# A change to a kernel

A Trainium2 kernel in raw Bass. Each change is traced through the code before it is run; then its result is given, and at the end why.

## The inputs

From the reference program:

~~~python
D_MODEL = 1024
BATCH = 1
SEQ = 512
DEPTH = 2
CHUNK = 64
N_META = 16
N_A_LAYERS = DEPTH // 2
N_B_LAYERS = DEPTH - N_A_LAYERS
CONV_W = 3
HEAD_DIM = 64
N_HEADS = D_MODEL // (2 * HEAD_DIM)
ROT_DIM = HEAD_DIM // 4
ROPE_THETA = 500000.0
Q_BLOCK = 128
N_GROUPS = 4
EXPERTS_PER_GROUP = 8
N_EXPERTS = N_GROUPS * EXPERTS_PER_GROUP
TOP_K = 2
D_EXPERT = 512
ROW_BLOCK = 128
EPS = 1e-6
kernel_name = "yoco_shortconv_diffattn_hiermoe"
_drawn_inputs = setup_inputs
def setup_inputs(seed: int = 0) -> dict:
    key = jax.random.key(seed)
    ks = jax.random.split(key, 24)
    d, f, e = D_MODEL, D_EXPERT, N_EXPERTS
    nrm = lambda k, shp, s: jax.random.normal(k, shp, jnp.float32) * s
    gain = lambda k, shp: 1.0 + 0.02 * jax.random.normal(k, shp, jnp.float32)
    return {
        "x": jax.random.normal(ks[0], (BATCH, SEQ, d), jnp.float32),
        "meta_tokens": nrm(ks[1], (N_META, d), 1.0),
        "a_norm": gain(ks[2], (N_A_LAYERS, d)),
        "a_w_in": nrm(ks[3], (N_A_LAYERS, d, 3 * d), d ** -0.5),
        "a_conv": nrm(ks[4], (N_A_LAYERS, CONV_W, d), CONV_W ** -0.5),
        "a_w_out": nrm(ks[5], (N_A_LAYERS, d, d), d ** -0.5),
        "kv_norm": gain(ks[6], (d,)),
        "w_kv": nrm(ks[7], (d, 2 * d), d ** -0.5),
        "b_norm": gain(ks[8], (N_B_LAYERS, d)),
        "b_w_q": nrm(ks[9], (N_B_LAYERS, d, d), d ** -0.5),
        "b_lambda": nrm(ks[10], (N_B_LAYERS, 4, HEAD_DIM), 0.1),
        "b_subln": gain(ks[11], (N_B_LAYERS, 2 * HEAD_DIM)),
        "b_w_out": nrm(ks[12], (N_B_LAYERS, d, d), d ** -0.5),
        "ffn_norm": gain(ks[13], (DEPTH, d)),
        "r_group": nrm(ks[14], (DEPTH, d, N_GROUPS), d ** -0.5),
        "r_group_b": nrm(ks[15], (DEPTH, N_GROUPS), 0.01),
        "r_expert": nrm(ks[16], (DEPTH, d, e), d ** -0.5),
        "r_expert_b": nrm(ks[17], (DEPTH, e), 0.01),
        "e_gate": nrm(ks[18], (DEPTH, e, d, f), d ** -0.5),
        "e_up": nrm(ks[19], (DEPTH, e, d, f), d ** -0.5),
        "e_down": nrm(ks[20], (DEPTH, e, f, d), f ** -0.5),
        "final_norm": gain(ks[21], (d,)),
    }
def setup_inputs(seed=0):
    import zlib
    import numpy as np
    out = dict(_drawn_inputs(seed))
    spreads = {}
    factors = {'b_norm': 3.684,
     'b_subln': 4.117,
     'r_group_b': 8.0,
     'r_expert_b': 3.019,
     'final_norm': 2.749}
    for name, (base, spread) in spreads.items():
        noise = np.random.default_rng([zlib.crc32(name.encode()), seed]).standard_normal(out[name].shape)
        drawn = base * np.exp(spread * noise) if base else spread * noise
        out[name] = __import__('jax').numpy.asarray(drawn.astype(out[name].dtype))
    for name, factor in factors.items():
        out[name] = (out[name] * factor).astype(out[name].dtype)
    return out
~~~

## The kernel

This version passes the check below. Parts that the changes do not touch are left out, as marked.

~~~python
import math
from contextlib import ExitStack
# ... lines 3 to 8 stand in the diff
ACT = mybir.ActivationFunctionType
AX = mybir.AxisListType.X
P = 128
D = 1024
KC = D // P
SEQ, META = 512, 16
NX = SEQ // P
LEN = SEQ + META
HALF = LEN // 2
W = 512
FE = 512
FC = FE // P
G, EPG = 4, 8
E = G * EPG
HD, NH = 64, 8
# ... lines 24 to 26 left out
C = 64
NBLK = -(-LEN // C)
SPREAD = 1024
EMPTY = 4 * SPREAD
DH = D // 2
MAXMORE = 16
# ... lines 33 to 45 stand in the diff
for _name, _n in (("ident", P), ("upper", P), ("ones", P), ("iota", E), ("iota100", EPG),
                  ("more", (NBLK - 1) * E), ("cos", 5 * ROT), ("sin", 5 * ROT), ("row", 10), ("slot", C), ("half", 1), ("head", 1), ("eps", 1), ("minus_half", NH)):
# ... lines 48 to 50 left out
def rows(t):
    return P if t < NX else META
def cols(t):
    return (META + t * P, META + (t + 1) * P) if t < NX else (0, META)
class Tally:
    def __init__(self, eng, sem):
        self.eng, self.sem, self.n = eng, sem, 0
    def order(self, ins):
        ins.then_inc(self.sem, 1)
        self.n += 1
        self.eng.wait_ge(self.sem, self.n)
def build(nc, x, meta_tokens, a_norm, a_w_in, a_conv, a_w_out, kv_norm, w_kv, b_norm, b_w_q, b_lambda, b_subln,
          b_w_out, ffn_norm, r_group, r_group_b, r_expert, r_expert_b, e_gate, e_up, e_down, final_norm, table, out):
    with ExitStack() as ctx:
        def sb(name, shape, dt=F32):
            return ctx.enter_context(nc.sbuf_tensor(name, shape, dt))
        def sem(name):
            return ctx.enter_context(nc.semaphore(name))
        hn_dram = [nc.dram_tensor(f"hn_rows{l}", [(LEN, SEQ)[l], D], F32).ap() for l in range(2)]
# ... lines 70 to 79 stand in the diff
        gain = sb("gain", [P, 5, KC])
        block_gain = sb("block_gain", [P, 2, KC])
        conv = sb("conv", [P, 3 * KC])
        wr = sb("wr", [P, 2, KC, G + E])
        rbias = sb("rbias", [P, 2, G + E])
# ... lines 85 to 88 left out
        gate = sb("gate", [P, 2, NX + 1])
# ... lines 90 to 99 left out
        actT = act17[:, :].rearrange("p (k n) -> p k n", k=KC)
# ... lines 101 to 110 left out
        before = act17[:, 1024:1216].rearrange("p (c n) -> p c n", n=E)
# ... lines 112 to 118 left out
        kT = arena[:, 0:KC * LEN].rearrange("p (k n) -> p k n", k=KC)
        V = arena[:, KC * LEN:KC * LEN + 5 * D].rearrange("p (t n) -> p t n", n=D)
        third = arena[:, KC * LEN + 5 * D:]
        actT2 = third.rearrange("p (k n) -> p k n", k=KC)
        more_w = arena[:, 0:3 * UNIT].rearrange("p (u n) -> p u n", u=3)
        tail = arena[:, 3 * UNIT:]
        src_more = tail[:, 0:(NBLK - 1) * E].bitcast(U32)
        dst_more = tail[:, 256:256 + (NBLK - 1) * E].bitcast(U32)
        row_of = tail[:, 512:832].rearrange("p (c n) -> p c n", n=E)
# ... lines 128 to 134 stand in the diff
        va = KC * LEN
# ... lines 136 to 141 stand in the diff
        q_pad = h[:, NX, 0:4 * P].rearrange("p (b c n) -> p b c n", b=2, c=2)
        final_gain = knat[:, :, :].rearrange("p b n -> p (b n)")
# ... lines 144 to 152 left out
        ps = ctx.enter_context(nc.psum_tensor("ps", [P, 8, W], F32))
        flat = ps[:, :, :].rearrange("p b n -> p (b n)")
# ... lines 155 to 157 left out
        ring_landed = [sem(f"ring_landed{s}") for s in range(RING)]
        unit_used = sem("unit_used")
# ... lines 160 to 165 stand in the diff
        rstd_ready = sem("rstd_ready")
        turned = [sem(f"turned{n}") for n in range(4)]
        turned_out = [sem(f"turned_out{n}") for n in range(4)]
        in_done, c_copied, u_taken, b_taken = sem("in_done"), sem("c_copied"), sem("u_taken"), sem("b_taken")
# ... lines 170 to 199 left out
        scores_done, max_ready, exp_done = sem("scores_done"), sem("max_ready"), sem("exp_done")
# ... lines 201 to 203 left out
        o_turned, oT_copied = sem("o_turned"), sem("oT_copied")
        final_landed, final_ready = sem("final_landed"), sem("final_ready")
        stored = [sem(f"stored{b}") for b in range(2)]
        block = ctx.enter_context(nc.Block())
# ... lines 208 to 216 stand in the diff
            return META + P * (i + 1)
        def score_view(n):
            i = STEPS[n][0]
# ... lines 220 to 230 stand in the diff
            eng.wait_ge(more_known, layer + 1)
            return eng.value_load(n_more_i[0:1, 0:1], min_val=0, max_val=MAXMORE)
        @block.sync
        def _(sp):
            free_at = {}
            def unit(n, src, **k):
                if n >= RING:
# ... lines 238 to 243 stand in the diff
            for t in range(1, NX):
# ... lines 245 to 247 left out
            for f in range(2):
                for s, part in enumerate((1, 2, 0)):
# ... lines 250 to 256 stand in the diff
                    sp.dma_start(dst.rearrange("p (k n) -> p k n", k=FC), w.rearrange("(f p) n -> p f n", p=P)).then_inc(landing, 16)
                else:
                    sp.dma_start(dst.rearrange("p (a m) -> p a m", a=2),
                                 w.rearrange("(a p c) n -> p a (c n)", a=2, c=KC // 2)).then_inc(landing, 16)
            def experts(layer):
# ... lines 262 to 269 stand in the diff
                                sp.wait_ge(unit_used, q * 6 + (U_MOE[layer] - 6 + 3 * u + done[part]))
                            expert_load(layer, part, bass.ds(q * 2 + u, 1), ring[:, n % RING, :], ring_landed[n % RING])
                            free_at[n % RING] = U_MOE[layer] + 3 * (E - 2 + u) + done[part]
# ... lines 273 to 276 left out
                with sp.If(more > 0):
                    sp.wait_ge(more_steps[layer], MORE_STEPS)
# ... lines 279 to 285 stand in the diff
            wkv = w_kv.rearrange("(p k) n -> p k n", k=KC)
            for f in range(4):
# ... lines 288 to 300 stand in the diff
            for t in range(NX):
# ... lines 302 to 306 left out
        def _(pool):
            def alone():
                pool.sem_inc(passed, 1)
# ... lines 310 to 379 left out
            pool.wait_ge(proj_done, len(JOBS))
            nc.gpsimd.memset(metaT, 0.0).then_inc(pads_clear, 1)
            nc.gpsimd.memset(q_pad, 0.0).then_inc(pads_clear, 1)
            pool.wait_ge(pads_clear, 2)
            pool.wait_ge(rot_copied, len(ROT_JOBS))
            for n, (i, hh) in enumerate(STEPS):
# ... lines 386 to 392 stand in the diff
                    root_heads(n // NH - 1)
            pool.wait_ge(q_padded, 2 * len(STEPS))
            root_heads(NX - 1)
            moe(1)
        @block.scalar
        def _(act):
            step = Tally(act, act_step)
            for i, g in enumerate((ffn_norm[0], kv_norm, ffn_norm[1], b_norm[0])):
                act.dma_start(gain[:, 1 + i, :], g.rearrange("(p k) -> p k", k=KC)).then_inc(param_landed, 16)
# ... lines 402 to 418 left out
            def norm_tile(phase, t):
                r = rows(t)
                if t >= 2:
                    act.wait_ge(turned[phase], t - 1)
                    if phase in (1, 3):
                        act.wait_ge(hn_stored[(phase - 1) // 2][t % 2], 16 * (t // 2))
# ... lines 425 to 442 stand in the diff
                    act.wait_ge(shifted, 2 * layer + k + 1)
                    e_view = (cand[:, 0:tiles_of(layer), 0:G], rv[:, 3, 0:tiles_of(layer)])[k]
                    nc.scalar.activation(e_view, e_view, ACT.Exp).then_inc(exped, 1)
                def pair(q, first):
                    for u in range(2):
                        base = U_MOE[layer] + 3 * u
                        act.wait_ge(unit_used, q * 6 + base + 2)
                        nc.scalar.activation(silu[:, u, :], ps[:, 2 + u, 0:FE // 2], ACT.Silu).then_inc(silu_ready, 1)
                        act.wait_ge(hidden_turned, E * layer + q * 2 + u + 1)
                        nc.scalar.copy(hT[:, u, :], ps[:, 4 + u, 0:FE // 2]).then_inc(hT_ready, 1)
                        act.wait_ge(unit_used, q * 6 + base + 3)
                        if not first:
                            act.wait_ge(scattered[layer][u], q * 16)
                        nc.scalar.copy(y_out[:, u, :], ps[:, 6 + u, :]).then_inc(y_ready, 1)
                pair(0, True)
                with act.Fori(1, PAIRS) as q:
                    pair(q, False)
                more = load_more(act, layer)
                with act.If(more > 0):
                    act.wait_ge(scattered[layer][0], 16 * PAIRS)
                    with act.Fori(0, more) as b:
                        act.wait_ge(more_up[layer], b + 1)
                        nc.scalar.activation(silu[:, 0, :], ps[:, 2, 0:FE // 2], ACT.Silu).then_inc(more_silu[layer], 1)
                        act.wait_ge(more_h_turned[layer], b + 1)
                        nc.scalar.copy(hT[:, 0, :], ps[:, 4, 0:FE // 2]).then_inc(more_hT[layer], 1)
                        act.wait_ge(more_down[layer], b + 2)
# ... lines 469 to 477 stand in the diff
            for p, (kind, f, t) in enumerate(JOBS):
                r = rows(t)
                act.wait_ge(proj_done, p + 1)
                if kind == "v":
                    if f == 0 and t == NX:
                        act.wait_ge(v_cleared, 1)
                    dst = V[0:r, t, f * W:(f + 1) * W]
                else:
                    n = ROT_JOBS.index(p)
                    if n >= 2:
# ... lines 488 to 493 stand in the diff
                if n >= 2:
# ... lines 495 to 497 left out
                nc.scalar.copy(probT[n % 2][:, 0:(i + 1) * P], flat[:, 4 * W:4 * W + (i + 1) * P]).then_inc(aT_copied, 1)
                nc.scalar.copy(metaT[0:META, n % 2, :], flat[0:META, 5 * W:5 * W + P]).then_inc(aT_copied, 1)
            def copy_o(i):
# ... lines 501 to 503 left out
                nc.scalar.copy(nat[:, i % 2, :], flat[:, 6 * W:8 * W]).then_inc(o_copied, 1)
# ... lines 505 to 510 left out
            for n, (i, hh) in enumerate(STEPS):
# ... lines 512 to 516 left out
                for c in range(2):
                    act.wait_ge(max_ready, 2 * n + c + 1)
                    nc.scalar.activation(prob[:, n % 3, c, 0:keys(i)], s[:, c, :], ACT.Exp, bias=small[:, 4 + 2 * (n % 2) + c:5 + 2 * (n % 2) + c],
# ... lines 520 to 528 stand in the diff
                if t >= 2:
                    act.wait_ge(stored[t % 2], 16 * (t // 2))
                root_mean_square(4, t)
# ... lines 532 to 585 stand in the diff
                pe.wait_ge(turned_out[1 + 2 * layer], t + 1)
                a = cols(t)[0]
                for k in range(KC):
                    last = mm(ps[0:r, 2, t * (G + E):(t + 1) * (G + E)], actT[:, k, a:a + r], wr[:, layer, k, :],
                              start=(k == 0), stop=(k == KC - 1))
                last.then_inc(logits_done, 1)
            def gate_up(b, pair_w):
                for k in range(KC):
                    a, c = divmod(k, KC // 2)
                    x = xT[:, b, (2 * c + a) * C:(2 * c + a + 1) * C]
                    for f in range(2):
                        w = pair_w[:, :, k * FE + f * FE // 2:k * FE + (f + 1) * FE // 2]
                        last = mm(ps[f * C:(f + 1) * C, 2 + b, :].rearrange("p (g n) -> p g n", g=2), x, w, start=(k == 0), stop=(k == KC - 1))
# ... lines 599 to 604 left out
            def turn_hidden(b):
                pe.sem_inc(passed, 1)
                for c in range(2):
                    last = nc.tensor.transpose(ps[:, 4 + b, c * P:(c + 1) * P], hidden[:, b, c * P:(c + 1) * P], ident)
                return last
            def down(b, w):
                for f in range(FC):
                    a, c = divmod(f, 2)
                    for o in range(2):
                        last = mm(ps[o * C:(o + 1) * C, 6 + b, :], hT[:, b, (2 * c + a) * C:(2 * c + a + 1) * C],
                                  w[:, f * D + o * DH:f * D + (o + 1) * DH], start=(f == 0), stop=(f == FC - 1))
                return last
            def table_rows(column, nt):
                for n in range(2 * nt):
                    for f in range(2):
# ... lines 620 to 640 stand in the diff
                span = (nt + 1) * E
                mm(ps[:, 3, 0:span], cst("upper"), member[:, 0:nt + 1, :].rearrange("p t e -> p (t e)"), start=True, stop=False)
                mm(ps[:, 3, 0:span], cst("ones"), before[:, 0:nt + 1, :].rearrange("p t e -> p (t e)"), start=False, stop=True
# ... lines 644 to 646 left out
                def pair(q, first, last_pair):
                    for u in range(2):
                        (gs, gv), (us, uv), (ds, dv) = (expert_unit(layer, q, u, part) for part in ("gate", "up", "down"))
                        pe.wait_ge(ring_landed[gs], gv)
                        pe.wait_ge(ring_landed[us], uv)
# ... lines 652 to 670 left out
                with pe.If(more > 0):
# ... lines 672 to 676 left out
                    with pe.Fori(0, more) as b:
# ... lines 678 to 683 left out
                        turn_hidden(0).then_inc(more_h_turned[layer], 1)
# ... lines 685 to 709 stand in the diff
                pe.wait_ge(roped, n + 1)
                if n >= 2:
                    pe.wait_ge(rot_copied, n - 1)
# ... lines 713 to 725 stand in the diff
            while nrot < len(ROT_JOBS):
                turn_rot(nrot)
                nrot += 1
            def scores(n):
                i, hh = STEPS[n]
# ... lines 731 to 750 left out
            def weigh(n):
# ... lines 752 to 757 left out
                for j in range(i + 1):
                    last = mm(o, probT[n % 2][:, j * P:(j + 1) * P], V[:, j, hh * P:(hh + 1) * P], start=False, stop=(j == i))
                last.then_inc(av_done, 1)
            def turn_o(i):
                pe.wait_ge(o_ready, i + 1)
                for k in range(KC):
                    last = nc.tensor.transpose(flat[:, 4 * W + k * P:4 * W + (k + 1) * P], nat[:, i % 2, k * P:(k + 1) * P], ident)
                last.then_inc(o_turned, 1)
            pe.wait_ge(rot_copied, len(ROT_JOBS))
            pe.wait_ge(proj_copied, len(JOBS))
            last_n = len(STEPS) - 1
# ... lines 769 to 774 stand in the diff
                    pe.wait_ge(oT_copied, n // NH)
                if 2 <= n <= last_n + 2:
                    turn_a(n - 2)
                if n >= 3:
                    weigh(n - 3)
# ... lines 780 to 786 stand in the diff
            step = Tally(dve, dve_step)
            order = step.order
            def rstd_tile(phase, t):
                r = rows(t)
                dve.wait_ge(squared, 5 * phase + t + 1)
                v.reciprocal(rstd[0:r, t:t + 1], ssq[0:r, t:t + 1]).then_inc(rstd_ready, 1)
            def gained(dst, t, g):
# ... lines 794 to 804 stand in the diff
            lp = stage_lam.rearrange("p (a b d) -> p a b d", a=2, b=2)
            order(v.tensor_tensor(lp[:, :, 0, :], lp[:, :, 0, :], lp[:, :, 1, :], ALU.mult))
            v.tensor_reduce(lam[:, 0:2], lp[:, :, 0, :], AX, ALU.add).then_inc(lam_ready, 1)
# ... lines 808 to 828 stand in the diff
                order(v.tensor_reduce(top, vals, AX, ALU.max))
                order(v.tensor_tensor(tmp, vals, bcast(top, width, 2), ALU.is_equal))
                order(v.scalar_tensor_tensor(tmp, tmp, -100.0, bcast(cst("iota100")[:, 0:width], n, 1), ALU.mult, ALU.add))
                order(v.tensor_reduce(index, tmp, AX, ALU.min))
                order(v.tensor_tensor(onehot, iota, bcast(index, width, 2), ALU.is_equal))
            def moe(layer):
                nt = tiles_of(layer)
                ph = 1 + 2 * layer
                def add_tile(t):
                    r, b = rows(t), 4 + 2 * (t % 2)
                    dve.wait_ge(out_done, (NX + 1) * layer + t + 1)
                    v.tensor_tensor(h[0:r, t, :], h[0:r, t, :], flat[0:r, b * W:(b + 2) * W], ALU.add).then_inc(mixed, 1)
                def norm_rest(t):
                    rstd_tile(ph, t)
# ... lines 843 to 848 stand in the diff
                lg = ps[:, 2, 0:nt * (G + E)].rearrange("p (t n) -> p t n", t=nt)
# ... lines 850 to 940 left out
                with dve.If(more > 0):
# ... lines 942 to 968 left out
                    with dve.Fori(0, more) as b:
# ... lines 970 to 972 left out
                        v.tensor_tensor(hidden[:, 0, :], silu[:, 0, :], ps[:, 2, FE // 2:], ALU.mult).then_inc(more_hidden[layer], 1)
                dve.nop()
            def combine(layer, t):
                r = rows(t)
                dve.wait_ge(y_landed[layer][t], 32)
                order(v.scalar_tensor_tensor(h[0:r, t, :], y_in(t, 0), gate[0:r, 0, t:t + 1], h[0:r, t, :], ALU.mult, ALU.add))
# ... lines 979 to 991 stand in the diff
                r = rows(t)
                dve.wait_ge(proj_copied, p + 1)
                if n:
                    dve.wait_ge(roped, n)
                X = knat[0:r, n % 2, :].rearrange("p (g d) -> p g d", d=HD)[:, :, 0:ROT]
                A = rope[0:r, 0:8 * ROT].rearrange("p (g d) -> p g d", g=8)
                B = rope[0:r, 8 * ROT:16 * ROT].rearrange("p (g d) -> p g d", g=8)
                cc = bcast(cst("cos", r)[:, t * ROT:(t + 1) * ROT], 8, 1)
                ss = bcast(cst("sin", r)[:, t * ROT:(t + 1) * ROT], 8, 1)
                hr = ROT // 2
                order(v.tensor_tensor(A, X, cc, ALU.mult))
                order(v.tensor_tensor(B[:, :, 0:hr], X[:, :, hr:], ss[:, :, 0:hr], ALU.mult))
                order(v.tensor_tensor(B[:, :, hr:], X[:, :, 0:hr], ss[:, :, hr:], ALU.mult))
                v.tensor_tensor(X, A, B, ALU.add).then_inc(roped, 1)
            def take_rot(n):
# ... lines 1007 to 1019 stand in the diff
            order(v.tensor_scalar(lam[:, 5:6], lam[:, 4:5], -LAM_INIT, None, ALU.add))
            def maxima(n):
                i = STEPS[n][0]
                s = score_view(n)
                for c0, c1 in ((0, 2),) if i < NX - 1 else ((0, 1), (1, 2)):
                    dve.wait_ge(scores_done, 2 * n + c1)
# ... lines 1026 to 1050 left out
            def take_o(i):
                dve.wait_ge(o_turned, i + 1)
                v.tensor_scalar(actT[:, :, i * P:(i + 1) * P], flat[:, 4 * W:6 * W].rearrange("p (k n) -> p k n", k=KC), subln[:, :], None,
                                ALU.mult).then_inc(oT_copied, 1)
            for n in range(len(STEPS)):
# ... lines 1056 to 1061 stand in the diff
                    norm_heads(n // NH - 1)
                if n >= NH and n % NH == 7:
                    take_o(n // NH - 1)
            difference(len(STEPS) - 1)
# ... lines 1066 to 1071 stand in the diff
                combine(1, t)
# ... lines 1073 to 1124 left out
~~~

## The check

Each version is built for the chip and then run in the instruction-level simulator with its race detector on. The run must end, and the outputs must be finite and agree with the reference within bounds. A version can fail by a data race, a semaphore race, a deadlock, NaN or inf, wrong values, a read of memory that it has not written, or a refusal by the build. The simulator fills memory that was never written with NaN and refuses most reads of bytes that still belong to an earlier tile.

## Change 1, to the kernel above

~~~diff
--- before.py
+++ after.py
@@ -3,6 +3,7 @@
 import concourse.bass as bass
 from concourse import mybir
 F32 = mybir.dt.float32
+F32R = mybir.dt.float32r
 U32 = mybir.dt.uint32
 I32 = mybir.dt.int32
 ALU = mybir.AluOpType
@@ -33,13 +34,20 @@
 MORE_STEPS = 2 * MAXMORE + 4
 RING = 6
 UNIT = KC * W
-U_IN, U_AOUT, U_MOE0 = 0, 6, 8
-U_KV = U_MOE0 + 3 * E
-U_Q = U_KV + 4
-U_BOUT = U_Q + 2
-U_MOE1 = U_BOUT + 2
+U_IN, U_AOUT = 0, 6
+U_MOE0 = U_AOUT + 4
+U_KVQ = U_MOE0 + 3 * E
+U_QT = U_KVQ + 12
+U_BOUT = U_QT + 1
+U_MOE1 = U_BOUT + 4
 U_MOE = (U_MOE0, U_MOE1)
-ORDER = (("down", "gate", "up"), ("gate", "up", "down"))
+ORDER = ("gate", "up", "down")
+assert all((U_MOE[l] + 3 * u) % RING < RING - 1 for l in range(2) for u in range(2))
+QUARTERS = 4
+S_IN, S_AOUT = 0, 3 * KC
+S_KVQ = S_AOUT + 2 * QUARTERS
+S_BOUT = S_KVQ + 6 * QUARTERS
+T_OUT, T_KVQ, T_BOUT = NX + 1, 2 * (NX + 1), 3 * (NX + 1)
 PAIRS = E // 2
 CONST = {}
 _at = 0
@@ -70,10 +78,14 @@
         y_dram = [nc.dram_tensor(f"expert_rows{l}", [2 * SPREAD, D], F32).ap() for l in range(2)]
         hn_halves = [a.rearrange("r (a n) -> (r a) n", a=2) for a in hn_dram]
         y_halves = [a.rearrange("r (a n) -> (r a) n", a=2) for a in y_dram]
+        with ExitStack() as names:
+            parts = [names.enter_context(nc.sbuf_tensor(f"parts{i}", [P, n], F32R))
+                     for i, n in enumerate([UNIT] * RING + [KC * LEN, KC * LEN, (NX + 1) * D, KC * LEN])]
+        ring_parts, (act17_parts, front_parts, middle_parts, third_parts) = parts[:RING], parts[RING:]
         ring = sb("ring", [P, RING, UNIT])
-        h = sb("h", [P, NX + 1, D])
         act17 = sb("act17", [P, KC * LEN])
         arena = sb("arena", [P, 2 * KC * LEN + (NX + 1) * D])
+        h = sb("h", [P, NX + 1, D])
         nat = sb("nat", [P, 2, D])
         knat = sb("knat", [P, 2, W])
         const = sb("const", [P, NCONST])
@@ -128,7 +140,7 @@
         rank_of = tail[:, 832:842]
         rank_b = tail[:, 842:852]
         tab_more = act17[:, 0:3 * 256].rearrange("p (c n) -> p c n", c=3)
-        stage = arena[:, 0:1600]
+        stage = knat[:, :, :].rearrange("p b n -> p (b n)")
         stage_r = stage[:, 0:2 * KC * (G + E)].rearrange("p (l n) -> p l n", l=2)
         stage_lam = stage[:, 576:832]
         stage_conv = stage[0:3 * KC, 832:960]
@@ -136,6 +148,12 @@
         c_gate = arena[:, va:va + 2 * LEN].rearrange("p (b n) -> p b n", b=2)
         cu = arena[:, va + 2 * LEN:va + 3 * LEN + 2]
         z = arena[:, va + 3 * LEN + 2:va + 4 * LEN + 2]
+        chunks = lambda ap: ap.rearrange("p (k n) -> p k n", k=KC)
+        act17_low = chunks(act17_parts[:, :])
+        front_high = chunks(front_parts[:, :])
+        third_part = chunks(third_parts[:, :])
+        w_high = middle_parts[:, 4 * LEN + 2:4 * LEN + 2 + 2 * UNIT // 4].rearrange("p (b k n) -> p b k n", b=2, k=KC)
+        qT = chunks(ring[:, U_QT % RING, :])
         prob = third[:, 0:6 * LEN].rearrange("p (b c n) -> p b c n", b=3, c=2)
         probT = (h[:, NX, 4 * P:8 * P], third[:, 6 * LEN:6 * LEN + 4 * P])
         metaT = third[:, 6 * LEN + 4 * P:6 * LEN + 6 * P].rearrange("p (b n) -> p b n", b=2)
@@ -160,6 +178,8 @@
         passed = sem("passed")
         dve_step, act_step = sem("dve_step"), sem("act_step")
         params_ready, conv_turned, conv_ready = sem("params_ready"), sem("conv_turned"), sem("conv_ready")
+        w_high_ready, w_low_ready = sem("w_high_ready"), sem("w_low_ready")
+        act_high_ready, act_low_ready = sem("act_high_ready"), sem("act_low_ready")
         lam_ready, lam_exp = sem("lam_ready"), sem("lam_exp")
         squared = sem("squared")
         scaled = sem("scaled")
@@ -208,9 +228,17 @@
         N_PARAM = 17
         def tiles_of(layer):
             return NX + 1 if layer == 0 else NX
+        A_OUT_AT = {KC - 3: (0,), KC - 2: (1,), KC - 1: (2, 3)}
+        SPLIT_ORDER = [0, 1]
+        for j in range(KC):
+            SPLIT_ORDER += [i for i in range(3 * j + 2, 3 * j + 5) if i < S_AOUT] + [S_AOUT + q for q in A_OUT_AT.get(j, ())]
+        SPLIT_ORDER += list(range(S_AOUT + QUARTERS, S_BOUT + 2 * QUARTERS))
+        SPLITS = {i: n + 1 for n, i in enumerate(SPLIT_ORDER)}
+        B_OUT_AT = {16 + i: S_BOUT + i for i in range(2 * QUARTERS)}
         JOBS = ([("k", f, t) for f in range(2) for t in range(NX + 1)]
                 + [("v", f, t) for f in range(2) for t in range(NX + 1)]
                 + [("q", f, t) for f in range(2) for t in range(NX)])
+        SPLIT_AFTER = {5 * u + q: S_KVQ + (u + 1) * QUARTERS + q for u in range(5) for q in range(QUARTERS)}
         ROT_JOBS = [p for p, j in enumerate(JOBS) if j[0] != "v"]
         STEPS = [(i, hh) for i in range(NX) for hh in range(NH)]
         def keys(i):
@@ -220,11 +248,35 @@
             if i < NX - 1:
                 return ps[:, 2 * (n % 2):2 * (n % 2) + 2, 0:keys(i)]
             return flat[:, 0:4 * W].rearrange("p (c n) -> p c n", c=2)[:, :, 0:keys(i)]
+        MADE = {m + 1 for m in range(U_AOUT, U_MOE0, 2)} | {m + 1 for m in range(U_KVQ, U_QT, 2)} | {m + 1 for m in range(U_BOUT, U_MOE1, 2)} | {U_QT}
+        def landing(n):
+            return 16 * sum(m not in MADE for m in range(n % RING, n + 1, RING))
         def landed(eng, n):
-            eng.wait_ge(ring_landed[n % RING], 16 * (n // RING + 1))
+            eng.wait_ge(ring_landed[n % RING], landing(n))
+        def weight_piece(i):
+            if i < S_AOUT:
+                j, s = divmod(i, 3)
+                n = U_IN + 3 * (j // 4) + s
+                at = lambda ap: chunks(ap)[:, :, (j % 4) * P:(j % 4 + 1) * P]
+                return at(ring[:, n % RING, :]), at(ring_parts[n % RING][:, :]), w_high[:, i % 2], n, None
+            base, first = (U_AOUT, S_AOUT) if i < S_KVQ else (U_KVQ, S_KVQ) if i < S_BOUT else (U_BOUT, S_BOUT)
+            f, q = divmod(i - first, QUARTERS)
+            n = base + 2 * f
+            a, b = q * UNIT // QUARTERS, (q + 1) * UNIT // QUARTERS
+            return ring[:, n % RING, a:b], ring_parts[n % RING][:, a:b], ring_parts[(n + 1) % RING][:, a:b], n, n + 1
+        def act_tile(i):
+            group, t = divmod(i, NX + 1)
+            a, b = cols(t)
+            if group == 3:
+                a, b = t * P, (t + 1) * P
+            src = (actT, actT2, flat[:, 0:KC * P].rearrange("p (k n) -> p k n", k=KC), actT)[group]
+            src = src[:, :, 0:rows(t)] if group == 2 else src[:, :, a:b]
+            high = (front_high, front_high, third_part, front_high)[group][:, :, a:b]
+            low = (act17_low, third_part, act17_low, act17_low)[group][:, :, a:b]
+            return src, high, low
         def expert_unit(layer, q, u, part):
-            n = U_MOE[layer] + 3 * u + ORDER[layer].index(part)
-            return n % RING, 16 * (n // RING + 1) + 16 * q
+            n = U_MOE[layer] + 3 * u + ORDER.index(part)
+            return n % RING, landing(n) + 16 * q
         def bcast(ap, n, at):
             return ap.unsqueeze(at).to_broadcast([*ap.shape[:at], n, *ap.shape[at:]])
         def load_more(eng, layer):
@@ -238,6 +290,9 @@
                     sp.wait_ge(unit_used, free_at[n % RING])
                 free_at[n % RING] = n + 1
                 sp.dma_start(ring[:, n % RING, :].rearrange("p (k n) -> p k n", **k), src).then_inc(ring_landed[n % RING], 16)
+            def split_unit(n, src):
+                unit(n, src, k=KC)
+                free_at[(n + 1) % RING] = n + 2
             sp.dma_start(h[:, 0, :], x[0, 0:P, :]).then_inc(x_landed[0], 16)
             sp.dma_start(const[:, :], table).then_inc(const_landed, 16)
             sp.dma_start(gain[:, 0, :], a_norm[0].rearrange("(p k) -> p k", k=KC)).then_inc(const_landed, 16)
@@ -250,7 +305,7 @@
                     unit(U_IN + 3 * f + s, w_in[:, :, part * D + f * W:part * D + (f + 1) * W], k=KC)
             w_o = a_w_out[0].rearrange("(k p) n -> p k n", p=P)
             for f in range(2):
-                unit(U_AOUT + f, w_o[:, :, f * W:(f + 1) * W], k=KC)
+                split_unit(U_AOUT + 2 * f, w_o[:, :, f * W:(f + 1) * W])
             def expert_load(layer, part, ex, dst, landing):
                 w = {"gate": e_gate, "up": e_up, "down": e_down}[part][layer, ex].rearrange("o a b -> (o a) b")
                 if part == "down":
@@ -262,8 +317,8 @@
                 done = {"gate": 2, "up": 2, "down": 3}
                 def pair(q, first):
                     for u in range(2):
-                        for part in ORDER[layer] if first else ("gate", "up", "down"):
-                            n = U_MOE[layer] + 3 * u + ORDER[layer].index(part)
+                        for j, part in enumerate(ORDER):
+                            n = U_MOE[layer] + 3 * u + j
                             if first:
                                 sp.wait_ge(unit_used, free_at[n % RING])
                             else:
@@ -279,7 +334,7 @@
                     with sp.Fori(0, more) as b:
                         ex = sp.value_load(more_i[0:1, 1, bass.ds(b, 1)], min_val=0, max_val=E - 1)
                         sp.wait_ge(more_down[layer], b + 1)
-                        for j, part in enumerate(ORDER[1]):
+                        for j, part in enumerate(ORDER):
                             expert_load(layer, part, bass.ds(ex, 1), more_w[:, j, :], more_w_landed[layer])
                 sp.nop()
             experts(0)
@@ -288,13 +343,14 @@
                 if f == 1:
                     for t in range(NX + 1):
                         sp.wait_ge(y_landed[0][t], 32)
-                unit(U_KV + f, wkv[:, :, f * W:(f + 1) * W], k=KC)
+                split_unit(U_KVQ + 2 * f, wkv[:, :, f * W:(f + 1) * W])
             wq = b_w_q[0].rearrange("(p k) n -> p k n", k=KC)
             for f in range(2):
-                unit(U_Q + f, wq[:, :, f * W:(f + 1) * W], k=KC)
+                split_unit(U_KVQ + 8 + 2 * f, wq[:, :, f * W:(f + 1) * W])
+            free_at[U_QT % RING] = U_QT + 1
             wo = b_w_out[0].rearrange("(k p) n -> p k n", p=P)
             for f in range(2):
-                unit(U_BOUT + f, wo[:, :, f * W:(f + 1) * W], k=KC)
+                split_unit(U_BOUT + 2 * f, wo[:, :, f * W:(f + 1) * W])
             experts(1)
             sp.wait_ge(o_ready, NX)
             sp.dma_start(final_gain, final_norm.partition_broadcast(P)).then_inc(final_landed, 16)
@@ -386,7 +442,7 @@
                 if n >= 2:
                     pool.wait_ge(scores_done, 2 * (n - 1))
                 for c in range(2):
-                    nc.gpsimd.tensor_copy(q_pad[c * HD:(c + 1) * HD, n % 2, c, :], actT[c * HD:(c + 1) * HD, hh, i * P:(i + 1) * P]
+                    nc.gpsimd.tensor_copy(q_pad[c * HD:(c + 1) * HD, n % 2, c, :], qT[c * HD:(c + 1) * HD, hh, i * P:(i + 1) * P]
                                           ).then_inc(q_padded, 1)
                 if n >= NH and n % NH == 5:
                     pool.wait_ge(q_padded, 2 * n + 2)
@@ -425,18 +481,62 @@
                 root_mean_square(phase, t)
                 act.wait_ge(rstd_ready, 5 * phase + t + 1)
                 nc.scalar.activation(nat[0:r, t % 2, :], h[0:r, t, :], ACT.Copy, scale=rstd[0:r, t:t + 1]).then_inc(scaled, 1)
+            def weight_high(i):
+                src, _, high, n, n_high = weight_piece(i)
+                landed(act, n)
+                if n_high is None:
+                    if i >= 2:
+                        act.wait_ge(in_done, i - 1)
+                elif n_high >= RING:
+                    act.wait_ge(unit_used, n_high - RING + 1)
+                if S_KVQ <= i < S_BOUT:
+                    f, q = divmod(i - S_KVQ, QUARTERS)
+                    for k in range(2):
+                        part = src[:, k * W:(k + 1) * W]
+                        nc.scalar.activation(part, part, ACT.Copy, scale=gain[:, 2 if f < 4 else 4, 2 * q + k:2 * q + k + 1]).then_inc(act_step, 1)
+                    step.n += 2
+                    act.wait_ge(act_step, step.n)
+                nc.scalar.copy(high, src).then_inc(w_high_ready, 1)
+            def act_high(i):
+                group, t = divmod(i, NX + 1)
+                if group == 0:
+                    act.wait_ge(turned_out[0], t + 1)
+                elif group == 1:
+                    act.wait_ge(b_taken, KC)
+                elif group == 2:
+                    act.wait_ge(turned[2], t + 1)
+                else:
+                    act.wait_ge(oT_copied, t + 1)
+                src, high, _ = act_tile(i)
+                nc.scalar.copy(high, src).then_inc(act_high_ready, 1)
             act.wait_ge(const_landed, 32)
             for t in range(NX + 1):
                 act.wait_ge(x_landed[t], 16)
                 norm_tile(0, t)
+                if t >= 1:
+                    act_high(t - 1)
+            act_high(NX)
+            weight_high(0)
+            weight_high(1)
             for j in range(KC):
+                weight_high(3 * j + 2)
                 act.wait_ge(in_done, 3 * j + 1)
                 if j >= 2:
                     act.wait_ge(u_taken, j - 1)
                 g = 2 * ((3 * j) % 4)
                 nc.scalar.copy(c_gate[:, j % 2, :].rearrange("p (a n) -> p a n", a=2), ps[:, g:g + 2, 0:HALF]).then_inc(c_copied, 1)
+                for i in (3 * j + 3, 3 * j + 4):
+                    if i < S_AOUT:
+                        weight_high(i)
+                for q in A_OUT_AT.get(j, ()):
+                    weight_high(S_AOUT + q)
+            act_high(T_OUT)
+            for q in range(QUARTERS):
+                weight_high(S_AOUT + QUARTERS + q)
             def moe(layer):
                 for t in range(tiles_of(layer)):
+                    if t + 1 < tiles_of(layer):
+                        act_high((T_OUT, T_BOUT)[layer] + t + 1)
                     act.wait_ge(mixed, (NX + 1) * layer + t + 1)
                     norm_tile(1 + 2 * layer, t)
                 for k in range(2):
@@ -469,9 +569,12 @@
                         nc.scalar.copy(y_out[:, 0, :], ps[:, 6, :]).then_inc(more_y[layer], 1)
                 act.nop()
             moe(0)
+            for q in range(QUARTERS):
+                weight_high(S_KVQ + q)
             for t in range(NX + 1):
                 act.wait_ge(combined[0], t + 1)
                 norm_tile(2, t)
+                act_high(T_KVQ + t)
                 if t == 0:
                     act.wait_ge(lam_ready, 1)
                     nc.scalar.activation(lam[:, 2:4], lam[:, 0:2], ACT.Exp).then_inc(lam_exp, 1)
@@ -488,6 +591,8 @@
                         act.wait_ge(rot_turned, n - 1)
                     dst = knat[0:r, n % 2, :]
                 nc.scalar.copy(dst, ps[0:r, 4 + p % 4, :]).then_inc(proj_copied, 1)
+                if p in SPLIT_AFTER:
+                    weight_high(SPLIT_AFTER[p])
             def copy_aT(n):
                 i = STEPS[n][0]
                 act.wait_ge(a_turned, n + 1)
@@ -520,9 +625,13 @@
                                          scale=HD ** -0.5, accum_out=small[:, 48 + 2 * (n % 3) + c:49 + 2 * (n % 3) + c]).then_inc(exp_done, 1)
                 if n >= 2:
                     copy_aT(n - 2)
+                if n in B_OUT_AT:
+                    weight_high(B_OUT_AT[n])
             for n in range(len(STEPS) - 2, len(STEPS)):
                 copy_aT(n)
             copy_o(NX - 1)
+            act.wait_ge(scores_done, 2 * len(STEPS))
+            act_high(T_BOUT)
             moe(1)
             for t in range(NX):
                 act.wait_ge(combined[1], t + 1)
@@ -532,54 +641,61 @@
         @block.tensor
         def _(pe):
             mm = nc.tensor.matmul
-            def turn(phase, t, free):
+            def turn(phase, t):
                 r = rows(t)
                 pe.wait_ge(scaled, 5 * phase + t + 1)
                 if t >= 1:
-                    pe.wait_ge(turned_out[phase], free(t))
+                    if phase == 2:
+                        pe.wait_ge(act_low_ready, T_KVQ + t)
+                    else:
+                        pe.wait_ge(turned_out[phase], t)
                 for k in range(KC):
                     last = nc.tensor.transpose(flat[:, k * P:k * P + r], nat[0:r, t % 2, k:D:KC], ident[0:r, 0:r])
                 last.then_inc(turned[phase], 1)
             pe.wait_ge(const_landed, 32)
             for t in range(NX + 1):
-                turn(0, t, lambda t: t)
+                turn(0, t)
             pe.wait_ge(param_landed, 16 * N_PARAM)
             nc.tensor.transpose(ps[:, 2, 0:3 * KC], stage_conv, ident[0:3 * KC, 0:3 * KC]).then_inc(conv_turned, 1)
-            pe.wait_ge(turned_out[0], NX + 1)
+            pe.wait_ge(act_low_ready, NX + 1)
             pe.wait_ge(conv_ready, 1)
             for j in range(KC):
                 for s in range(3):
                     g = 3 * j + s
                     n = U_IN + 3 * (j // 4) + s
-                    if j % 4 == 0:
-                        landed(pe, n)
+                    pe.wait_ge(w_low_ready, SPLITS[g])
                     if g >= 4:
                         jj, ss = divmod(g - 4, 3)
                         pe.wait_ge((c_copied, u_taken, b_taken)[ss], jj + 1)
                     b = 2 * (g % 4)
-                    w = ring[:, n % RING, :].rearrange("p (k n) -> p k n", k=KC)
+                    _, low, high, _, _ = weight_piece(g)
                     for k in range(KC):
-                        for a in range(2):
-                            last = mm(ps[:, b + a, 0:HALF], w[:, k, (j % 4) * P:(j % 4 + 1) * P], actT[:, k, a * HALF:(a + 1) * HALF],
-                                      start=(k == 0), stop=(k == KC - 1))
+                        for i, (w, acts) in enumerate(((high, front_high), (high, act17_low), (low, front_high))):
+                            for a in range(2):
+                                last = mm(ps[:, b + a, 0:HALF], w[:, k, :], acts[:, k, a * HALF:(a + 1) * HALF],
+                                          start=(k == 0 and i == 0), stop=(k == KC - 1 and i == 2))
                     last.then_inc(in_done, 1)
                     if j % 4 == 3:
                         pe.wait_ge(in_done, g + 1)
                         pe.sem_inc(unit_used, 1)
-            def out_proj(layer, t, src, col0):
+            def product(bank, high, low, n, first_piece):
+                w_low, w_high = (chunks(ring_parts[m % RING][:, :]) for m in (n, n + 1))
+                for k in range(KC):
+                    if first_piece is not None and k % 2 == 0:
+                        pe.wait_ge(w_low_ready, SPLITS[first_piece + k // 2])
+                    for i, (x, w) in enumerate(((high, w_high), (high, w_low), (low, w_high))):
+                        last = mm(bank, x[:, k, :], w[:, k, :], start=(k == 0 and i == 0), stop=(k == KC - 1 and i == 2))
+                return last
+            def out_proj(layer, t):
                 r, n = rows(t), (U_AOUT, U_BOUT)[layer]
-                if t == 0:
-                    if layer == 0:
-                        pe.wait_ge(b_taken, KC)
-                    landed(pe, n)
-                    landed(pe, n + 1)
+                tile = (T_OUT, T_BOUT)[layer] + t
+                pe.wait_ge(act_low_ready, tile + 1)
                 if t >= 2:
                     pe.wait_ge(mixed, (NX + 1) * layer + t - 1)
                 b = 4 + 2 * (t % 2)
+                _, high, low = act_tile(tile)
                 for f in range(2):
-                    w = ring[:, (n + f) % RING, :].rearrange("p (k n) -> p k n", k=KC)
-                    for k in range(KC):
-                        last = mm(ps[0:r, b + f, :], src[:, k, col0:col0 + r], w[:, k, :], start=(k == 0), stop=(k == KC - 1))
+                    last = product(ps[0:r, b + f, :], high, low, n + 2 * f, (S_AOUT, S_BOUT)[layer] + f * QUARTERS if t == 0 else None)
                 last.then_inc(out_done, 1)
             def logits(layer, t):
                 r = rows(t)
@@ -620,21 +736,21 @@
                         last = mm(ps[f * C:(f + 1) * C, 2, column:column + E], at_slot[:, n, :], row_of[:, n, :],
                                   start=(n == 0), stop=(n == 2 * nt - 1))
                 return last
-            def moe(layer, src, col):
+            def moe(layer):
                 nt = tiles_of(layer)
                 ph = 1 + 2 * layer
                 for t in range(nt):
-                    out_proj(layer, t, src, col(t))
+                    out_proj(layer, t)
                     if t == nt - 1:
                         pe.wait_ge(out_done, (NX + 1) * layer + nt)
-                        pe.sem_inc(unit_used, 2)
+                        pe.sem_inc(unit_used, 4)
                     if t == 0:
                         pe.wait_ge(params_ready, 4)
                     if t >= 1:
-                        turn(ph, t - 1, lambda t: t)
+                        turn(ph, t - 1)
                     if t >= 2:
                         logits(layer, t - 2)
-                turn(ph, nt - 1, lambda t: t)
+                turn(ph, nt - 1)
                 logits(layer, nt - 2)
                 logits(layer, nt - 1)
                 pe.wait_ge(members, layer + 1)
@@ -685,25 +801,21 @@
                         pe.wait_ge(more_hT[layer], b + 1)
                         down(0, more_w[:, 2, :]).then_inc(more_down[layer], 1)
                 pe.nop()
-            moe(0, actT2, lambda t: cols(t)[0])
+            moe(0)
             def project(p):
                 kind, f, t = JOBS[p]
                 r = rows(t)
-                n = {"k": U_KV, "v": U_KV + 2, "q": U_Q}[kind] + f
-                src, a = (actT2, t * P) if kind == "q" else (actT, cols(t)[0])
-                if t == 0:
-                    landed(pe, n)
+                u = p // 5 if kind != "q" else 4 + f
                 if p >= 4:
                     pe.wait_ge(proj_copied, p - 3)
-                if kind == "k" and f == 0:
-                    pe.wait_ge(turned_out[2], min(2 * t + 2, 2 * NX + 1))
-                w = ring[:, n % RING, :].rearrange("p (k n) -> p k n", k=KC)
-                for k in range(KC):
-                    last = mm(ps[0:r, 4 + p % 4, :], src[:, k, a:a + r], w[:, k, :], start=(k == 0), stop=(k == KC - 1))
+                if p <= NX:
+                    pe.wait_ge(act_low_ready, T_KVQ + t + 1)
+                _, high, low = act_tile(T_KVQ + t)
+                last = product(ps[0:r, 4 + p % 4, :], high, low, U_KVQ + 2 * u, S_KVQ + u * QUARTERS if t == 0 else None)
                 last.then_inc(proj_done, 1)
                 if t == (NX - 1 if kind == "q" else NX):
                     pe.wait_ge(proj_done, p + 1)
-                    pe.sem_inc(unit_used, 1)
+                    pe.sem_inc(unit_used, 2)
             def turn_rot(n):
                 _, f, t = JOBS[ROT_JOBS[n]]
                 r = rows(t)
@@ -713,13 +825,13 @@
                 for c in range(4):
                     last = nc.tensor.transpose(ps[:, 2 + n % 2, c * P:c * P + r], knat[0:r, n % 2, c * P:(c + 1) * P], ident[0:r, 0:r])
                 last.then_inc(rot_turned, 1)
-            turn(2, 0, None)
-            turn(2, 1, lambda t: 2 * t)
+            turn(2, 0)
+            turn(2, 1)
             nrot = 0
             for p in range(len(JOBS)):
                 project(p)
                 if p + 2 <= NX:
-                    turn(2, p + 2, lambda t: 2 * t)
+                    turn(2, p + 2)
                 while p >= NX - 1 and nrot < len(ROT_JOBS) and ROT_JOBS[nrot] <= p - 1:
                     turn_rot(nrot)
                     nrot += 1
@@ -769,6 +881,8 @@
             for n in range(len(STEPS) + 3):
                 if n <= last_n:
                     scores(n)
+                if n == last_n:
+                    pe.sem_inc(unit_used, 1)
                 if NH <= n <= last_n and n % NH == 7:
                     pe.wait_ge(aT_copied, 2 * (n - 2))
                     turn_o(n // NH - 1)
@@ -780,7 +894,7 @@
             turn_o(NX - 1)
             pe.wait_ge(oT_copied, NX)
             pe.wait_ge(o_copied, NX)
-            moe(1, actT, lambda t: t * P)
+            moe(1)
         @block.vector
         def _(dve):
             v = nc.vector
@@ -794,11 +908,22 @@
                 r = rows(t)
                 return v.tensor_tensor(dst, flat[:, 0:KC * P].rearrange("p (k n) -> p k n", k=KC)[:, :, 0:r],
                                        bcast(gain[:, g, :], r, 2), ALU.mult)
+            def weight_low(i):
+                src, low, high, _, _ = weight_piece(i)
+                dve.wait_ge(w_high_ready, SPLITS[i])
+                v.tensor_tensor(low, src, high, ALU.subtract).then_inc(w_low_ready, 1)
+            def act_low(i):
+                src, high, low = act_tile(i)
+                dve.wait_ge(act_high_ready, i + 1)
+                return v.tensor_tensor(low, src, high, ALU.subtract).then_inc(act_low_ready, 1)
             dve.wait_ge(const_landed, 32)
             for t in range(NX + 1):
                 rstd_tile(0, t)
                 dve.wait_ge(turned[0], t + 1)
                 gained(actT[:, :, cols(t)[0]:cols(t)[1]], t, 0).then_inc(turned_out[0], 1)
+                if t >= 1:
+                    act_low(t - 1)
+            act_low(NX)
             dve.wait_ge(conv_turned, 1)
             v.tensor_copy(conv[:, :], ps[:, 2, 0:3 * KC]).then_inc(conv_ready, 1)
             dve.wait_ge(param_landed, 16 * N_PARAM)
@@ -808,21 +933,33 @@
             order(v.tensor_scalar(subln[:, :], subln[:, :], 1.0 - LAM_INIT, None, ALU.mult))
             order(v.memset(cu[:, 0:2], 0.0))
             dve.wait_ge(conv_ready, 1)
+            weight_low(0)
+            weight_low(1)
             halves = lambda ap: ap.rearrange("p (a n) -> p a n", a=2)
             for j in range(KC):
                 g = 3 * j + 1
                 b = 2 * (g % 4)
+                weight_low(3 * j + 2)
                 dve.wait_ge(c_copied, j + 1)
                 dve.wait_ge(in_done, g + 1)
                 v.tensor_tensor(halves(cu[:, 2:]), halves(c_gate[:, j % 2, :]), ps[:, b:b + 2, 0:HALF], ALU.mult).then_inc(u_taken, 1)
+                if 3 * j + 3 < S_AOUT:
+                    weight_low(3 * j + 3)
                 dve.wait_ge(u_taken, j + 1)
                 order(v.tensor_scalar(z, cu[:, 0:LEN], conv[:, j:j + 1], None, ALU.mult))
                 for k in (1, 2):
                     order(v.scalar_tensor_tensor(z, cu[:, k:k + LEN], conv[:, k * KC + j:k * KC + j + 1], z, ALU.mult, ALU.add))
+                if 3 * j + 4 < S_AOUT:
+                    weight_low(3 * j + 4)
+                for q in A_OUT_AT.get(j, ()):
+                    weight_low(S_AOUT + q)
                 b = 2 * ((g + 1) % 4)
                 dve.wait_ge(in_done, g + 2)
                 v.tensor_tensor(halves(actT2[:, j, :]), halves(z), ps[:, b:b + 2, 0:HALF], ALU.mult).then_inc(b_taken, 1)
                 dve.wait_ge(b_taken, j + 1)
+            act_low(T_OUT)
+            for q in range(QUARTERS):
+                weight_low(S_AOUT + QUARTERS + q)
             def first_max(vals, n, width, top, index, onehot):
                 tmp = work[:, 0:n, 0:width]
                 iota = bcast(cst("iota")[:, 0:width], n, 1)
@@ -843,6 +980,8 @@
                     dve.wait_ge(turned[ph], t + 1)
                     gained(actT[:, :, cols(t)[0]:cols(t)[1]], t, ph).then_inc(turned_out[ph], 1)
                 for t in range(nt):
+                    if t + 1 < nt:
+                        act_low((T_OUT, T_BOUT)[layer] + t + 1)
                     add_tile(t)
                     norm_rest(t)
                 dve.wait_ge(logits_done, (NX + 1) * layer + nt)
@@ -979,13 +1118,12 @@
                 v.scalar_tensor_tensor(h[0:r, t, :], y_in(t, 1), gate[0:r, 1, t:t + 1], h[0:r, t, :], ALU.mult, ALU.add
                                        ).then_inc(combined[layer], 1)
             moe(0)
+            for q in range(QUARTERS):
+                weight_low(S_KVQ + q)
             for t in range(NX + 1):
                 combine(0, t)
                 rstd_tile(2, t)
-                dve.wait_ge(turned[2], t + 1)
-                gained(actT[:, :, cols(t)[0]:cols(t)[1]], t, 2).then_inc(turned_out[2], 1)
-                if t < NX:
-                    gained(actT2[:, :, t * P:(t + 1) * P], t, 4).then_inc(turned_out[2], 1)
+                act_low(T_KVQ + t)
             def rotate(n):
                 p = ROT_JOBS[n]
                 _, f, t = JOBS[p]
@@ -1007,13 +1145,17 @@
                 kind, f, t = JOBS[ROT_JOBS[n]]
                 r = rows(t)
                 dve.wait_ge(rot_turned, n + 1)
-                dst, a = (kT, cols(t)[0]) if kind == "k" else (actT, t * P)
+                dst, a = (kT, cols(t)[0]) if kind == "k" else (qT, t * P)
                 src = ps[:, 2 + n % 2, :].rearrange("p (c n) -> p c n", c=4)[:, :, 0:r]
                 v.tensor_copy(dst[:, 4 * f:4 * f + 4, a:a + r], src).then_inc(rot_copied, 1)
-            for n in range(len(ROT_JOBS)):
-                rotate(n)
-                if n >= 1:
-                    take_rot(n - 1)
+            for p in range(len(JOBS)):
+                if p in ROT_JOBS:
+                    n = ROT_JOBS.index(p)
+                    rotate(n)
+                    if n >= 1:
+                        take_rot(n - 1)
+                if p in SPLIT_AFTER:
+                    weight_low(SPLIT_AFTER[p])
             take_rot(len(ROT_JOBS) - 1)
             dve.wait_ge(lam_exp, 1)
             order(v.tensor_tensor(lam[:, 4:5], lam[:, 3:4], lam[:, 2:3], ALU.subtract))
@@ -1056,6 +1198,8 @@
                 maxima(n)
                 if n >= 1:
                     difference(n - 1)
+                if n in B_OUT_AT:
+                    weight_low(B_OUT_AT[n])
                 if n >= NH and n % NH == 4:
                     mean_heads(n // NH - 1)
                 if n >= NH and n % NH == 5:
@@ -1066,6 +1210,7 @@
             mean_heads(NX - 1)
             norm_heads(NX - 1)
             take_o(NX - 1)
+            act_low(T_BOUT)
             moe(1)
             dve.wait_ge(final_landed, 16)
             for t in range(NX):
~~~

### Trace

1. Hunks in order.
 - `F32R` is added.
 - Unit numbers change, with one `ORDER`, piece bases `S_*` and tile bases `T_*`.
 - `parts`: F32R tensors opened and closed before `ring`, `act17` and `arena`; `h` moves behind them.
 - `stage` moves to `knat`. The views `act17_low`, `front_high`, `third_part`, `w_high` and `qT` are new.
 - Four semaphores; `SPLIT_ORDER`, `SPLITS`, `B_OUT_AT`, `SPLIT_AFTER`; `MADE`, `landing`, `weight_piece`, `act_tile`.
 - SP: `split_unit`, and the slot of `U_QT` reserved. Pool: reads `qT`.
 - ACT: `weight_high`, `act_high`. PE: three products per chunk, new waits, `unit_used` steps of 4, 2 and 1.
 - DVE: `weight_low`, `act_low`; the phase-2 `gained` is removed; the rotate loop runs over `JOBS`.

2. Aliasing. Do the F32R names cover the right bytes? The parts are 6x4096, 4224, 4224, 5120 and 4224 elements. After they close, `ring` takes 24576, `act17` 4224, `arena` 2*4224+5120=13568. The order matches and the byte sizes 16384, 16896 and 20480 are all multiples of 512, so no padding shifts them. The move of `h` makes the run contiguous. `w_high` lies at middle 4*528+2=2114 to 4162, inside 5120 and just past `z`. `stage_conv` ends at 960, and `knat` has 1024 columns. Peak space does not grow.

3. Unit numbers. U_MOE0=10, U_KVQ=106, U_QT=118, U_BOUT=119, U_MOE1=123. `unit_used` goes 6 (in), 10, 106, then 2 for each of six projections to 118, 1 after the last scores to 119, and 4 to 123. These agree with the bases. Gate slots are 4 and 1, then 3 and 0, so each gate/up pair is adjacent.

4. Landing counts. Unit 13 in slot 1 counts 1 and 13 but not made unit 7: 32, and two DMAs have landed there. Unit 124 in slot 4 leaves out 118, which no DMA fills. Expert loops add `16 * q`, one load per slot per pair. The counts hold.

5. Slot reuse. Unit 7 (slot 1) is written by ACT after `n_high - RING + 1`=2, so units 0 and 1 are used. Unit 9 (slot 3) waits for 4. Unit 107 (slot 5) waits for 102, the last u=0 gate and up. Unit 120 (slot 0) waits for 115, reached at 116. SP loads 119 into slot 5 after 114, when made unit 113 is spent. Slot 4 holds unit 112, then `qT`, then 124: DVE writes `qT` after `rot_turned` of a q job, which PE reaches after the v matmuls. The Trainium skill's TensorE page states that matmuls start and complete in program order, so 112 has been read. SP waits for 119 before loading 124. Whether `scores` waits for `q_padded` is in left-out lines; Pool itself waits on `scores_done` two steps back for its double buffer, and nothing printed contradicts the wait.

6. Do the split counters match their order? `SPLIT_ORDER` is 0,1, then for j=0 2,3,4, for j=5 17,18,19 and 24, for j=6 20,21,22 and 25, for j=7 23,26,27, then 28 to 63. ACT and DVE both run 0,1; `3j+2`; `3j+3`; `3j+4`; the output pieces; 28 to 31; 32 to 35; 36 to 55 by `SPLIT_AFTER`; 56 to 63 at n=16 to 23. The counters match.

7. Input projection, deadlock? `weight_high(i)` waits `in_done` i-1, which frees `w_high[i%2]`. For j=3: ACT piece 11 needs g=9 done. Piece 9 was split in j=2, and its bank needs `b_taken` 2, given in j=1. ACT then copies c and makes 12 and 13 after g=10 and g=11. g=11 needs piece 11, split by DVE at the top of j=3, and `u_taken` 3 from j=2. First trip: pieces 0, 1, then 2 after g=0. Last: 23 after g=21. At j=5, piece 24 needs `unit_used` 2, given at j=3. At the tail, piece 28 needs 4, given at g=21. No cycle.

8. Activation tiles. Group 0 overwrites `actT` in place after ACT has copied it; PE waits `act_low_ready` 5. Group 1 rewrites `front_high` only after `b_taken` 8, so every in-projection read is complete. Within `moe(0)`, `act_high` 6 and `act_low` 6 precede `add_tile(0)`. This matters because `turn(ph, 0)` stands behind `out_proj(1)`, which waits for 7. The early placement closes that cycle.

9. Phase 2. ACT copies PSUM banks 0-1 to `third_part`, and DVE reads the same banks afterwards through `act_high_ready`, so the two readers do not collide. `turn(2, t)` waits `T_KVQ + t`, the previous low. PE turns tiles 0 and 1, then project 0, turn 2, project 1, turn 3, project 2, turn 4; projects 0 to 3 need no copy from ACT, which is still in its norm loop. Project 4 waits for copies after that loop. No cycle.

10. Does the removed gain return? Piece q of a KV or Q unit scales k=`2 * q + k` by gain column 2 or 4. The load is `(p k) n` and the turn takes `k:D:KC`, so row p*8+k meets the same index. The two in-place activations are counted and waited before the high copy.

11. Rotate loop against `SPLIT_AFTER`. At p=1 DVE `take_rot(0)` waits for PE's `turn_rot(0)` after project 4, which needs copy 0 only. PE next issues `turn_rot(1)`, (2), (3); roped 4 needs copy 3, which needs `rot_turned` 2. Piece 39 is split at p=3, before project 5 needs it. At p=8 piece 43 follows `take_rot(7)`, whose turn follows project 8; project 10 then starts. For p=10 to 18 DVE only splits. At p=20 `rotate(10)` precedes `take_rot(9)`, turned after project 10. The last pieces, 52 to 55, come at p=20 to 23 and feed project 24. `turn_rot(10)` needs `rot_copied` 9, given at p=9. It drains.

12. Layer 1. `front_high` covers `kT`; does ACT write it while scores are running? `act.wait_ge(scores_done, 2 * len(STEPS))` stands in front of `act_high(T_BOUT)`, so no. The low of tile t overwrites `actT` columns tP to (t+1)P. `gained(t)` writes META+tP onward, overlapping 16 columns of tile t+1. It waits `turned` t+1, whose transpose follows `out_proj(t+1)`; `act_low(t+1)` came earlier still. For t=0: tile 1 is split, multiplied, then columns 16 to 144 are rewritten. Closed.

13. Other arena reuse. `V` covers the old `w_high`, all read by g=23. `third_part` is read until the last q projection; Pool's `metaT` memset waits `proj_done` 28, and `prob` follows the scores. `stage` in `knat` is read before `params_ready` and `lam_ready`, and the first K copy comes after ACT waits for the latter.

14. Operand legality and values. Each F32R matmul operand is written under an F32R name by `copy` or `subtract`. Widths 264, 512, 128 and 16 are even and each output fits a bank. `start` falls once per bank, at k=0, i=0; `stop` at k=7, i=2. high*high+high*low+low*high drops only low*low, so the values stay near fp32. The Trainium skill does not state further limits on float32r.

15. Weighing. No fault was found. The riskiest new access is ACT writing `front_high` over `kT`, closed by the `scores_done` wait; next is the overlap of `gained` with the layer-1 lows, closed by the PE order. The remaining doubt is the hidden `stage` users and unseen limits on float32r. The forecast is a pass.

Verdict before the run: it passes the check (chance of passing: 77 in 100).

### Result

The version deadlocked.

~~~text
DeadlockException: Deadlock detected!
simulate(): machine quiescent with 16 timeline(s) still parked — deadlock:
  core 0 I-1694: parked on SemWait { wait: SyncWait { sync_type: semaphore, id: 230, ant_name: Some("a_turned"), wait_mode: sem_ge_imm, wait_value: Some(22), wait_reg: None }, receive_overhead_ns: 4 }
  core 0 I-194: parked on SemWait { wait: SyncWait { sync_type: semaphore, id: 113, ant_name: Some("unit_used"), wait_mode: sem_ge_imm, wait_value: Some(119), wait_reg: None }, receive_overhead_ns: 0 }
  core 0 I-5266: parked on SemWait { wait: SyncWait { sync_type: semaphore, id: 239, ant_name: Some("oT_copied"), wait_mode: sem_ge_imm, wait_value: Some(2), wait_reg: None }, receive_overhead_ns: 12 }
  core 0 I-635: parked on SemWait { wait: SyncWait { sync_type: semaphore, id: 226, ant_name: Some("scores_done"), wait_mode: sem_ge_imm, wait_value: Some(50), wait_reg: None }, receive_overhead_ns: 35 }
[cut]
~~~

## Trying a fix

The message, cut before any DVE line, parks ACT on `a_turned` 22, which is `copy_aT(21)` in its step 23. PE is parked on `oT_copied` 2 in its own step 23, in front of `turn_a(21)`. That count comes from DVE's `take_o(1)`, also in step 23. The change put `weight_low(B_OUT_AT[23])`, piece 63, before it, and this waits for `w_high_ready` 64, which ACT gives only after `copy_aT(21)`. So ACT, PE and DVE wait in a ring. Pool's `scores_done` 50 (step 26) and SP's `unit_used` 119 only follow. Step 23 alone has both a piece and a `take_o`. DVE must give `oT_copied` first. Moving the split behind `take_o` does that and keeps the order of `SPLITS`; ACT's order can stay.

~~~diff
--- before.py
+++ after.py
@@ -1199,6 +1199,4 @@
                 if n >= 1:
                     difference(n - 1)
-                if n in B_OUT_AT:
-                    weight_low(B_OUT_AT[n])
                 if n >= NH and n % NH == 4:
                     mean_heads(n // NH - 1)
@@ -1207,4 +1205,6 @@
                 if n >= NH and n % NH == 7:
                     take_o(n // NH - 1)
+                if n in B_OUT_AT:
+                    weight_low(B_OUT_AT[n])
             difference(len(STEPS) - 1)
             mean_heads(NX - 1)
~~~

`take_o(1)` now needs only `o_turned` 2, which PE gives before its wait. PE then runs `turn_a(21)`, ACT copies and makes piece 63, and DVE splits it before `maxima(24)`. Pieces 56 to 63 keep their order and counts, and no space changes. Moving them behind `mean_heads` and `norm_heads` only gives those steps earlier. The remaining risk is what the deadlock hid: the layer-1 output projection over `kT`, its column overlaps, and the final values. Chance of passing: 85 in 100.

The patched version passed the check.

The run confirms that the patched version finishes, passes the race detector and gives values within bounds; it was not run on a chip. The patch cures the fault: it adds no wait and drops none, and only the DVE's order within a trip changes. The K/V/Q split loop needed no mending. The two hunks make one move, and no part of the change is given up. The body of `turn_a`, which has to give `a_turned`, stands in left-out lines. The try's "DVE must give `oT_copied` first" says too much: by the printed waits, `weight_high` in front of `copy_aT` on ACT would also open the ring, though that was not run.

## Why change 1 failed

The rule comes from the code: each engine runs its own stream in order, so a semaphore wait holds back everything after it, counts that other engines need included. Before the change, `take_o` had no split in front of it in its trip and itself waited only for `o_turned`. A chip would hang too: the Trainium skill's architecture page says that engines have separate streams and synchronize only through semaphores.

The trace in hindsight. No step followed the attention loop's waits across ACT, PE and DVE. Step 6 placed "56 to 63 at n=16 to 23" and closed with "The counters match", which compares only the order in which ACT and DVE take pieces; it assumed that each engine can reach its piece. Steps 7 and 11 traced cycles for the input pieces, the first layer's output pieces (24 and 28) and the K/V/Q pieces, but the second layer's output pieces got none.

Trips 16 to 22 do not meet PE's wait for `oT_copied`, so sampling only n=16 would have missed the fault.

Step 11 also misplaces a turn: with `p >= NX - 1` and NX=4, `turn_rot(0)` to `turn_rot(2)` follow project 3, not project 4. That slip does not change its conclusion, and the patched version ran through that loop. Step 6's orders and counts themselves hold; what proves false is step 15's forecast of a pass, which rested on no walk of that loop.

To carry over. When work that hands data from one engine to another is inserted into a pipelined loop, walk the waits of every engine through each kind of trip, those where it coincides with a conditional stage (here n=23) included, as well as matching counter order.
